# A change to a kernel

A Trainium2 kernel in raw Bass for eight cores. Each change is traced through the code before it is run; then its result is given, and at the end why.

## The inputs

From the reference program:

~~~python
D_MODEL = 1024
BATCH = 8
SEQ = 2048
DEPTH = 1
DEC_BATCH = 128
DEC_SEQ = 4
PAST_LEN = 16384
PAGE_SIZE = 128
N_META = 16
POOL_WINDOWS = (2, 4, 8, 16)
N_POOL_GROUPS = len(POOL_WINDOWS)
POOL_W = D_MODEL // 2
POOL_GC = POOL_W // N_POOL_GROUPS
POOL_BUF = max(POOL_WINDOWS) - 1
CONV_W = D_MODEL - POOL_W
CONV_HEADS = 4
CONV_K = 3
CONV_BUF = CONV_K - 1
MIX_W = POOL_W + CONV_W
IN_W = POOL_W + 3 * CONV_W
D_FF = 4 * D_MODEL
EPS = 1e-6
kernel_name = "hymba_pool_shortconv_decode_step"
def setup_inputs(seed: int = 0) -> dict:
    key = jax.random.key(seed)
    ks = jax.random.split(key, 16)
    f32 = jnp.float32
    n = lambda k, s, sc: jax.random.normal(k, s, f32) * sc
    return {
        "x_prompt": n(ks[0], (BATCH, SEQ, D_MODEL), 1.0),
        "x_sample": n(ks[1], (DEC_BATCH, DEC_SEQ, D_MODEL), 1.0),
        "state_pool": n(ks[2], (DEPTH, DEC_BATCH, POOL_BUF, POOL_W), 1.0),
        "state_conv": n(ks[3], (DEPTH, DEC_BATCH, CONV_BUF, CONV_W), 1.0),
        "meta_tokens": n(ks[4], (N_META, D_MODEL), 1.0),
        "norm1_g": 1.0 + n(ks[5], (DEPTH, D_MODEL), 0.05),
        "w_in": n(ks[6], (DEPTH, D_MODEL, IN_W), D_MODEL ** -0.5),
        "pool_w": n(ks[7], (DEPTH, N_POOL_GROUPS, POOL_GC, POOL_GC), POOL_GC ** -0.5),
        "pool_scale": 1.0 + n(ks[8], (DEPTH, POOL_W), 0.1),
        "conv_w": n(ks[9], (DEPTH, CONV_K, CONV_W), CONV_K ** -0.5),
        "w_out": n(ks[10], (DEPTH, MIX_W, D_MODEL), MIX_W ** -0.5),
        "norm2_g": 1.0 + n(ks[11], (DEPTH, D_MODEL), 0.05),
        "w1": n(ks[12], (DEPTH, D_MODEL, D_FF), D_MODEL ** -0.5),
        "w2": n(ks[13], (DEPTH, D_FF, D_MODEL), D_FF ** -0.5),
        "final_g": 1.0 + n(ks[14], (D_MODEL,), 0.05),
    }
~~~

## The kernel

This version passes the check below. Parts that the changes do not touch are left out, as marked.

~~~python
import contextlib
import numpy as np
import concourse.bass as bass
import concourse.mybir as mybir
from concourse.bass_utils import run_bass_kernel_spmd
F32 = mybir.dt.float32
BF16 = mybir.dt.bfloat16
U8 = mybir.dt.uint8
ALU = mybir.AluOpType
AF = mybir.ActivationFunctionType
N_CORES = 8
D = 1024
# ... lines 13 to 16 left out
NS = NSEQ_S * TS
# ... lines 18 to 20 left out
NG = len(PROMPT_COLS)
LAST = NG - 1
SKIP = tuple(NMETA if g == 0 else 0 for g in range(NG))
CSKIP = tuple(NMETA - 2 if g == 0 else 0 for g in range(NG))
SCOLS = tuple(NS if g == LAST else 0 for g in range(NG))
M_OUT = tuple(PROMPT_COLS[g] + SCOLS[g] for g in range(NG))
N_IN = tuple(SKIP[g] + M_OUT[g] for g in range(NG))
NB = max(N_IN)
H = 16
UL = H + max(PROMPT_COLS)
NBLK = 4
NSTEP = NBLK * NG
TM = M_OUT[LAST] // 2
UP7 = tuple(range(2, 19))
DOWN7 = tuple(range(1, 18))
DOWN8 = (0, 18)
DIFF3 = (2, 3, 4, 5, 6, 9, 14)
class Engine:
    def __init__(self, queue):
        self.queue = queue
        self.passed = {}
    def wait_ge(self, sem, count):
        if count > self.passed.get(id(sem), 0):
# ... lines 44 to 50 stand in the diff
        return nc.dram_tensor(name, list(shape), F32, kind="ExternalOutput").ap()
    xg = [din("x%d" % g, [4, 128, 1024] if g < 2 else [128, 8, N_IN[g]]) for g in range(NG)]
    cst_d = din("cst", [128, 40])
    sp_d = din("sp", [128, 4, 240])
    sc_d = din("sc", [128, 4, 32])
    win0_d = din("win0", [4, 128, 2, 4, 128])
    win_d = din("win", [3, 4, 128, 8, 128])
    pwt_d = din("pwt", [128, 4, 128])
    wout_d = din("wout", [2, 128, 4, 1024])
    w1_d = din("w1", [8, 128, 8, 512])
    w2_d = din("w2", [4, 4, 128, 8, 256])
    yg = [dout("y%d" % g, [4, 128, 2, M_OUT[g]] if g < LAST else [2, 2, 128, 4, TM]) for g in range(NG)]
    npp = dout("npp", [128, 4, 15])
# ... lines 64 to 70 stand in the diff
        if at is None:
            off = cur[0]
            cur[0] += (nbytes + 63) // 64 * 64
        else:
            off = at
        assert off + nbytes <= TOTAL, (off, nbytes)
        v = big[:, off:off + nbytes].bitcast(dt)
        if pattern:
            v = v.rearrange(pattern, **kw)
        return v
    X_OFF, X = [], []
# ... lines 82 to 100 left out
    WIN = [carve(8 * 512 * 2, BF16, "p (c k e) -> p c k e", c=4, k=8) for _ in range(4)]
    WOUT_OFF = cur[0]
    WOUT = carve(8 * 1024 * 2, BF16, "p (k e) -> p k e", k=8)
# ... lines 104 to 109 left out
    PT = [carve(UL * 4, F32) for _ in range(2)]
    R2_END = cur[0]
    MD_OFF = cur[0]
    MD = [carve(8 * NB * 2, BF16, "p (k n) -> p k n", k=8) for _ in range(2)]
    CV_OFF = cur[0]
    carve(4 * M_OUT[LAST] * 4, F32)
    CV0 = carve(2 * NB * 4, F32, "p (t n) -> p t n", t=2, at=CV_OFF)
    CV1 = carve(2 * NB * 4, F32, "p (t n) -> p t n", t=2, at=UBS_OFF)
    CVL = carve(4 * M_OUT[LAST] * 4, F32, "p (t n) -> p t n", t=4, at=CV_OFF)
    SQ_OFF = cur[0]
    SQ = [carve(2 * NB * 4, F32, "p (t n) -> p t n", t=2) for _ in range(2)]
    ACC = carve(2 * NB * 4, F32, "p (t n) -> p t n", t=2)
    HI_OFF = cur[0]
    HI = carve(NB * 2, BF16)
    LO = carve(NB * 2, BF16)
    RS = carve(NB * 4, F32)
    PWF = carve(512 * 4, F32, "p (g c) -> p g c", g=4, at=H2_OFF[4])
    PWS = carve(512 * 2, BF16, "p (g c) -> p g c", g=4, at=H2_OFF[4] + 2048)
    CT = carve(4 * NB * 4, F32, "p (c n) -> p c n", c=4, at=H2_OFF[2])
    STG = [carve(4096, F32, "p (k n) -> p k n", k=2, at=o) for o in [X_OFF[2] + 4096 * j for j in range(3)] + [X_OFF[3] + 8192]]
    U1 = carve(4 * UL * 4, F32, "p (c n) -> p c n", c=4, at=X_OFF[3])
# ... lines 131 to 137 stand in the diff
    assert A2_OFF[0] + 8 * NB * 2 <= R2_END and A2_OFF[0] >= R2 + 4 * UL * 4 + 4 * 304 * 4
    A2 = [carve(8 * NB * 2, BF16, "p (c n) -> p c n", c=8, at=o) for o in A2_OFF]
    MD1_OFF = MD_OFF + 8 * NB * 2
    WS1 = [{j: wtile(R2 + (3 * u + q) * 2048) for q, j in enumerate((1, 2, 4))} for u in range(2)]
    SPLIT = [carve(2 * 256 * 2, BF16, "p (k f) -> p k f", k=2, at=o) for o in (R2 + 16384, MD1_OFF + 6144)]
    WS2 = [{1: wtile(R2 + 12288), 2: wtile(R2 + 14336), 4: wtile(MD1_OFF)}, {1: wtile(MD1_OFF + 2048), 2: wtile(MD1_OFF + 4096)}]
    assert R2 + 16384 + 1024 <= A2_OFF[0] and MD1_OFF + 6144 + 1024 <= CV_OFF
    HALF = 4 * (NB // 2) * 2
    ASUM_OFF, XSUM_OFF, RT_OFF = CV_OFF, CV_OFF + 3 * HALF, CV_OFF + 6 * HALF
    RT = [carve(NB * 4, F32, at=RT_OFF + j * NB * 4) for j in range(4)]
    assert RT_OFF + 4 * NB * 4 <= cur[0]
    RB = [carve(2 * NB * 4, F32, "p (t n) -> p t n", t=2, at=MD1_OFF + i * 2 * NB * 4) for i in range(2)]
    S3L = [[wtile(R0 + (2 * layer + u) * 2048) for u in range(2)] for layer in range(2)]
    RBL = [carve(2 * NB * 4, F32, "p (t n) -> p t n", t=2, at=R0 + 8192 + i * 2 * NB * 4) for i in range(2)]
    SQL = [carve(2 * NB * 4, F32, "p (t n) -> p t n", t=2, at=H2_OFF[0] + i * 2 * NB * 4) for i in range(2)]
    ACCL = carve(2 * NB * 4, F32, "p (t n) -> p t n", t=2, at=H2_OFF[1])
    HIL, LOL = (carve(NB * 2, BF16, at=H2_OFF[1] + 2 * NB * 4 + i * NB * 2) for i in range(2))
    RSL = carve(NB * 4, F32, at=H2_OFF[1] + 2 * NB * 4 + 2 * NB * 2)
    assert 4 * NB * 4 <= 8 * N_IN[0] * 2 and 4 * NB * 4 <= 8 * N_IN[1] * 2
    HIN, LON = (carve(NB * 2, BF16, at=R0 + 8192 + i * NB * 2) for i in range(2))
    RSN = carve(NB * 4, F32, at=R0 + 8192 + 2 * NB * 2)
    def squares(v):
        n = M_OUT[v % 5]
        at = [H2_OFF[0], H2_OFF[0] + 2 * NB * 4, H2_OFF[1], H2_OFF[1] + 2 * NB * 4]
        if v == 11:
            at = [H2_OFF[2], at[2], H2_OFF[2] + 2 * NB * 4, at[3]]
        return [carve(2 * n * 4, F32, "p (t n) -> p t n", t=2, at=o) for o in at]
    TSQ = carve(2 * M_OUT[LAST] * 4, F32, "p (t n) -> p t n", t=2, at=RT_OFF)
    OUT = [carve(8 * TM * 4, F32, "p (k n) -> p k n", k=8, at=H2_OFF[2 + i]) for i in range(2)]
# ... lines 167 to 169 left out
    PSP = [psall[:, i * 1024:(i + 1) * 1024].rearrange("p (t n) -> p t n", t=2) for i in range(4)]
# ... lines 171 to 179 left out
    def ahalves(i):
        h = M_OUT[i % NG] // 2
        return [[A2[i % 2][:, 4 * k:4 * k + 4, c * h:(c + 1) * h] for c in range(2)] for k in range(2)]
    def sums_at(off, g):
        h = M_OUT[g] // 2
        return [carve(4 * h * 2, BF16, "p (k n) -> p k n", k=4, at=off + j * 4 * h * 2) for j in range(4 if g == LAST else 3)]
    def xsums(i):
        t = sums_at(XSUM_OFF, i % NG)
        return {1: t[0], 2: t[1], 4: t[2], 3: t[3] if i % NG == LAST else xhalves(i % NG)[0][1]}
    def asums(i):
        t = sums_at(ASUM_OFF, i % NG)
# ... lines 191 to 203 stand in the diff
    def stats(v):
        if v in (10, 11):
            return squares(v)[1:], squares(v)[0], HIN, LON, RSN
        return (SQ, ACC, HI, LO, RS) if v < 10 else (SQL, ACCL, HIL, LOL, RSL)
    def square_at(v, j):
        sq, acc, hi, lo, rs = stats(v)
        return acc if j == 0 else sq[j - 1] if v in (10, 11) else sq[j % 2]
    def four(kind, i):
        return [(kind, i, p) for p in range(4)]
    def two(kind, g):
        return [(kind, g, p) for p in range(2)]
# ... lines 215 to 218 left out
    for i in range(NSTEP - 3):
        ROUND += [("D", i, u) for u in range(2)] if i in DOWN7 else [("d", i, p) for p in DORDER[i]]
        ROUND += [("U", i + 2, u) for u in range(2)]
    ROUND += [("D", 17, u) for u in range(2)] + four("d", 18) + four("f", NSTEP - 1) + four("f", NSTEP)
# ... lines 223 to 225 left out
    for kind, g, p in ROUND:
# ... lines 227 to 242 left out
        elif kind == "f" and g in FPLACE:
# ... lines 244 to 249 left out
        reach[2 * q] = reach[2 * q + 1] = (TM if (kind, g) in (("f", NSTEP - 1), ("f", NSTEP)) else M_OUT[g % NG] if kind in "odf"
# ... lines 251 to 257 left out
    def downs(i):
        return 2 * sum(j < i for j in DOWN7)
# ... lines 260 to 278 left out
    def tail_pair(p):
        return PSP[(p + 1) % 2]
    def tail_squares(half, p):
        return (TSQ if p == 0 else SQL[p % 2])[:, :, half * TM:half * TM + TM]
    SQUARE_V = (0, 5, 76, 80)
    with contextlib.ExitStack() as st:
        def sem(name):
            return st.enter_context(nc.semaphore(name))
        cst_in, pwf_in, sp_in, sc_in = sem("cst_in"), sem("pwf_in"), sem("sp_in"), sem("sc_in")
        x_in = [[sem("x%d_%d_in" % (g, j)) for j in range(4)] if g < 2 else sem("x%d_in" % g) for g in range(NG)]
        win0_in = [sem("win0_%d_in" % j) for j in range(4)]
# ... lines 290 to 296 stand in the diff
        cast_v, cast_a = sem("cast_v"), sem("cast_a")
        u_full, c_full, h_full, b_full, o_full = sem("u_full"), sem("c_full"), sem("h_full"), sem("b_full"), sem("o_full")
        f_full, d_full, t_full, stat_full, fold_full = sem("f_full"), sem("d_full"), sem("t_full"), sem("stat_full"), sem("fold_full")
        u_out_v, u_out_a, us_out, c_out_v, c_out_a, cs_out = sem("u_out_v"), sem("u_out_a"), sem("us_out"), sem("c_out_v"), sem("c_out_a"), sem("cs_out")
        u_taken = sem("u_taken")
        z_done, y_done, x_mixed, relu_done, x_added = sem("z_done"), sem("y_done"), sem("x_mixed"), sem("relu_done"), sem("x_added")
        squared_v, squared_a = sem("squared_v"), sem("squared_a")
        up_full, up_last_full, down_full, down_last_full = sem("up_full"), sem("up_last_full"), sem("down_full"), sem("down_last_full")
        down_added, down_last_added, taken, made = sem("down_added"), sem("down_last_added"), sem("taken"), sem("made")
        seeded = sem("seeded")
        rectified, raised = sem("rectified"), sem("raised")
        w1_sum, w1_diff, w2_sum, w2_diff = sem("w1_sum"), sem("w1_diff"), sem("w2_sum"), sem("w2_diff")
        x_sum, x_diff, a_sum = sem("x_sum"), sem("x_diff"), sem("a_sum")
        u_halo, scan0_done, scan_done, ws_kept, pool0_done, pool_done, spool = (sem("u_halo"), sem("scan0_done"), sem("scan_done"), sem("ws_kept"),
                                                                                 sem("pool0_done"), sem("pool_done"), sem("spool"))
        tap = [sem("tap%d" % c) for c in range(4)]
        stap = [sem("stap%d" % c) for c in range(4)]
        z_halo = [sem("z_halo%d" % c) for c in range(4)]
        pws_set, wout_folded = sem("pws_set"), sem("wout_folded")
        sq_done, sum_chain, hi_done, ln_done, rs_done, applied = sem("sq_done"), sem("sum_chain"), sem("hi_done"), sem("ln_done"), sem("rs_done"), sem("applied")
        t_added, t_sq, t_sum, t_gain_a, t_gain_p, t_ln, t_rs, t_scaled = (sem("t_added"), sem("t_sq"), sem("t_sum"), sem("t_gain_a"), sem("t_gain_p"),
                                                                          sem("t_ln"), sem("t_rs"), sem("t_scaled"))
# ... lines 319 to 322 left out
        def downed(n, j):
            return (down_last_full, n) if j == 4 else (down_full, 6 * (n - 1) + ORDER[j])
# ... lines 325 to 334 left out
        def w2_ready(b, u, j):
            return (w2_diff, 2 * b + u + 1) if j == 3 else (w2_sum, 3 * (2 * b + u) + (1, 2, 4).index(j) + 1)
        def x_ready(i, j):
            return (x_diff, sum(v <= i for v in DIFF3)) if j == 3 else (x_sum, 3 * (ups(i) // 2) + (2, 1, 4).index(j) + 1)
        def a_ready(i, j):
            return a_sum, 4 * (downs(i) // 2) + (3, 2, 1, 4).index(j) + 1
        def emptied(kind, g, p, first=0):
# ... lines 342 to 344 left out
            if kind == "D":
                return added(downs(g) + p + 1, {1: 4, 5: 3, 2: 2}[first])
# ... lines 347 to 359 left out
        def squared(i, p):
            at = relus(i) + p
            on_v = sum(relus(v // 4) + v % 4 <= at for v in SQUARE_V)
            return (squared_v, on_v) if 4 * i + p in SQUARE_V else (squared_a, at + 1 - on_v)
# ... lines 364 to 369 left out
        def _(queue):
# ... lines 371 to 422 left out
        def _(queue):
# ... lines 424 to 428 left out
            def warm(n):
                for _ in range(n):
                    queue.matmul(out=PSP[2][:, 1, 0:128], lhsT=ONES, rhs=ONES, start=True, stop=True)
            def gained(g, k):
                if g == 0:
                    e.wait_ge(gained_v, k + 1)
                elif k in (1, 4, 6, 7):
# ... lines 436 to 438 left out
            def first_stat(j):
                e.wait_ge(first_sum, j + 1)
                ins = queue.matmul(out=PSP[3][:, 0, 0:N_IN[0]], lhsT=ONES32, rhs=SQ4[j][:, 0, 0:N_IN[0]], start=(j == 0), stop=(j == 3))
                if j == 3:
                    ins.then_inc(stat_full, 1)
# ... lines 444 to 446 left out
            def u_step(g, j):
# ... lines 448 to 450 left out
                for c in range(4):
                    ps = claim("u", g, c // 2) if j == 0 and c % 2 == 0 else PSP[pair("u", g, c // 2)]
                    for k in (2 * j, 2 * j + 1):
                        gained(g, k)
                        ins = queue.matmul(out=ps[:, c % 2, 0:N_IN[g]], lhsT=WIN0K[:, k, c, :], rhs=H2[g][:, k, :], start=(k == 0), stop=(k == 7))
                    if j == 3 and c % 2 == 1:
                        ins.then_inc(u_full, 1)
# ... lines 458 to 467 left out
            def fold(q):
# ... lines 469 to 474 left out
                for t in range(2):
                    ins = queue.matmul(out=PSP[3][:, t, :], lhsT=PWS[:, q, :], rhs=WOUT[:, q, t * 512:(t + 1) * 512], start=True, stop=True)
                ins.then_inc(fold_full, 1)
            def in_proj(kind, g, p, full, fold_at=None, stat_at=None, sum_at=None):
# ... lines 479 to 481 left out
                ps = claim(kind, g, p)
                for t in range(2):
# ... lines 484 to 486 left out
                    for k in range(8):
# ... lines 488 to 493 left out
                        ins = queue.matmul(out=ps[:, t, 0:n], lhsT=WIN0K[:, k, c, :] if q == 0 else WIN[q][:, c, k, :], rhs=H2[g][:, k, skip:],
# ... lines 495 to 497 left out
                ins.then_inc(full, 1)
            def mixed_chunk(g, k):
# ... lines 500 to 503 left out
                elif k < 4:
# ... lines 505 to 514 left out
            def out_proj(g, p, stat_at=None):
                n, m = M_OUT[g], MD[g % 2]
                order = (4, 5, 6, 7, 0, 1, 2, 3) if g == 0 else (4, 5, 0, 1, 2, 3, 6, 7)
                ps = claim("o", g, p)
                parts = (order[:6], order[6:]) if p == 0 else (order,)
                for part in parts:
                    for t in range(2):
                        d = 2 * p + t
                        for k in part:
# ... lines 524 to 526 left out
                            ins = queue.matmul(out=ps[:, t, 0:n], lhsT=WOUT[:, k, d * 128:(d + 1) * 128], rhs=m[:, k, 0:n],
                                               start=(k == order[0]), stop=(k == order[7]))
                ins.then_inc(o_full, 1)
            def up(i, p, stat_at=None):
                b, g = divmod(i, NG)
                n, h = M_OUT[g], p // 2
                ps = claim("f", i, p)
                e.wait_ge(w1_in[b % 2][h], 16 * (b // 2 + 1))
                for t in range(2):
                    f = 2 * (p % 2) + t
                    for k in range(8):
# ... lines 538 to 541 left out
                        ins = queue.matmul(out=ps[:, t, 0:n], lhsT=W1H[b % 2][h][:, k, f * 128:(f + 1) * 128], rhs=H2[g][:, k, SKIP[g]:],
                                           start=(k == 0), stop=(k == 7))
                ins.then_inc(f_full, 1)
# ... lines 545 to 548 left out
            def product(kind, i, u, j, first, w, x, done):
                h, out = M_OUT[i % NG] // 2, bank(kind, i, u, first)
                if j == 4:
                    widen((kind, i, u, 1), x)
                for t in range(2):
                    for k in range(4):
                        ins = queue.matmul(out=out[:, t * h:(t + 1) * h], lhsT=rows(w, k)[:, t * 128:(t + 1) * 128], rhs=x[:, k, 0:h],
                                           start=(j == first != 2 and t + k == 0), stop=(t == 1 and k == 3), skip_group_check=True)
                ins.then_inc(done, 1)
            def up_head(i, u):
                b, x, n = i // NG, xhalves(i % NG), ups(i) + u
                w, xs = w1q(b, u), xsums(i)
# ... lines 561 to 564 left out
                product("U", i, u, 1, 1, [w[0][0]], x[0][0], up_full)
# ... lines 566 to 569 left out
                product("U", i, u, 5, 5, w1s(b, u, 1), xs[1], up_full)
            def up_body(i, u, between=None):
                b, x, n = i // NG, xhalves(i % NG), ups(i) + u
                w, xs = w1q(b, u), xsums(i)
# ... lines 574 to 576 left out
                product("U", i, u, 6, 1, w1s(b, u, 2), xs[2], up_full)
                product("U", i, u, 2, 2, [w[0][1]], x[1][0], up_full)
                if between is not None:
                    between()
                e.wait_ge(*w1_ready(b, u, 4))
                e.wait_ge(*took(n + 1, 5))
                product("U", i, u, 3, 5, w1s(b, u, 4), x[1][1], up_full)
                e.wait_ge(*w1_ready(b, u, 3))
                e.wait_ge(*x_ready(i, 3))
                e.wait_ge(*took(n + 1, 6))
                product("U", i, u, 7, 1, w1s(b, u, 3), xs[3], up_full)
            def up_last(i, u):
                b, n = i // NG, ups(i) + u
                e.wait_ge(*x_ready(i, 4))
                e.wait_ge(*built(n + 1, 22))
# ... lines 592 to 605 stand in the diff
                e.wait_ge(*a_ready(i, 1))
# ... lines 607 to 613 stand in the diff
                product("D", i, u, 6, 1, w2s(b, u, 2), xs[2], down_full)
                product("D", i, u, 2, 2, [w[0][1]], x[1][0], down_full)
                e.wait_ge(*w2_ready(b, u, 4))
                e.wait_ge(*added(n + 1, 5))
                product("D", i, u, 3, 5, w2s(b, u, 4), x[1][1], down_full)
                e.wait_ge(*w2_ready(b, u, 3))
                e.wait_ge(*a_ready(i, 3))
# ... lines 621 to 641 stand in the diff
                ins.then_inc(d_full, 1)
            def tail_up(half, p):
                lo, h = half * TM, p // 2
                ps = claim("f", NSTEP - 1 + half, p)
                for t in range(2):
                    f = 2 * (p % 2) + t
                    for k in range(8):
                        ins = queue.matmul(out=ps[:, t, 0:TM], lhsT=W1H[1][h][:, k, f * 128:(f + 1) * 128], rhs=H2[LAST][:, k, lo:lo + TM],
                                           start=(k == 0), stop=(k == 7))
                ins.then_inc(f_full, 1)
            def tail_down(half, p, part=None):
                i = 4 * half + p
                if i < 2:
                    e.wait_ge(relu_done, relus(NSTEP) + (2, 4)[i])
                else:
                    e.wait_ge(t_added, i - 1)
                for t in range(2):
                    for f in range(8):
# ... lines 660 to 666 stand in the diff
                out = PSP[2][:, half, 0:TM]
                e.wait_ge(t_sum, (3, 4)[half])
                parts = (0, 2, 3) if half else (0,)
                for p in parts:
                    if p:
                        e.wait_ge(t_sq, 4 * half + p + 1)
                    for t in range(2):
                        ins = queue.matmul(out=out, lhsT=ONES32, rhs=tail_squares(half, p)[:, t, :], start=(p + t == 0), stop=(p == parts[-1] and t == 1))
                ins.then_inc(stat_full, 1)
            e.wait_ge(ones_set, 1)
            warm(90)
# ... lines 678 to 817 left out
        def pool0(e, queue, g):
            u, L = ubuf(g), H + PROMPT_COLS[g]
            u_there(e, g, 0)
            if g >= 2:
                e.wait_ge(o_full, 4 * (g - 2) + 4)
# ... lines 823 to 843 left out
        def free_a2(e, i, p):
# ... lines 845 to 852 left out
            elif i == 1:
                e.wait_ge(o_full, 20)
            else:
                before = min(i, NSTEP - 1) - 2
                if before in DOWN7:
                    e.wait_ge(down_last_full, downs(before + 1))
                else:
                    e.wait_ge(d_full, plain(before + 1))
        def rbuf(i, p):
            return (RB if i < 2 else RBL)[p % 2]
        def region_free(e):
            e.wait_ge(spool, 16)
            e.wait_ge(pool_done, 15)
            e.wait_ge(y_done, 10)
            for done in (npp_out, nps_out, ncp_out, ncs_out):
                e.wait_ge(done, 16)
        def weight_sum(queue, dst, w, s1, s2, j):
            (a11, a12), (a21, a22) = w
# ... lines 871 to 878 stand in the diff
                    e.wait_ge(d_full, DORDER[0].index(2 + u) + 1)
                elif b == NBLK - 1:
                    e.wait_ge(up_last_full, ups(NG * b))
            else:
                if b:
                    e.wait_ge(down_last_full, downs(NG * b - 1) + u + 1)
                else:
                    region_free(e)
                    for v in range(4):
                        e.wait_ge(*squared(1, v))
                if j > 1:
# ... lines 890 to 898 stand in the diff
        @block.vector
        def _(queue):
            e = Engine(queue)
            def gain(g, k):
                e.wait_ge(cst_in, 16)
                e.wait_ge(x_in[g][k // 2], 16)
                queue.tensor_scalar(out=H2[g][:, k:k + 1, :], in0=X[g][:, k:k + 1, :], scalar1=g1T[:, k:k + 1], scalar2=None, op0=ALU.mult).then_inc(gained_v, 1)
            def halves(g, j, sq, after=0):
                n = N_IN[g]
                t = SQ4[j]
                e.wait_ge(first_sq, sq)
# ... lines 910 to 947 left out
            def z_out(g, p):
                c0, lo, n = 2 * p, (0 if g == 0 else H) + CSKIP[g], PROMPT_COLS[g] + SKIP[g] - CSKIP[g]
                ps = PSP[pair("h", g, p)]
# ... lines 951 to 957 left out
                ins = queue.tensor_tensor(out=z, in0=ps[:, :, 0:n], in1=y, op=ALU.mult)
                if SCOLS[g]:
                    zs = ZBS[:, c0:c0 + 2, 32:96]
                    e.wait_ge(cs_out, p + 1)
                    ins = queue.tensor_tensor(out=zs, in0=ps[:, :, n:n + NS], in1=zs, op=ALU.mult)
                ins.then_inc(z_done, 1)
# ... lines 964 to 989 left out
            def pool(g, c):
                w, L, i = POOL_WIN[c], H + PROMPT_COLS[g], 3 * g + c - 1
                e.wait_ge(scan_done, i + 1)
                if g >= 2:
                    e.wait_ge(o_full, 4 * (g - 2) + 4)
                queue.scalar_tensor_tensor(out=MD[g % 2][:, c, 0:L - H], in0=ubuf(g)[:, c, H:L], scalar=-float(w), in1=PT[i % 2][:, H:L],
                                           op0=ALU.mult, op1=ALU.add).then_inc(pool_done, 1)
            def spool0():
                e.wait_ge(us_out, 1)
                e.wait_ge(sp_in, 16)
                e.wait_ge(o_full, 12)
# ... lines 1001 to 1016 left out
            def y_out_pair(g, p):
# ... lines 1018 to 1023 left out
                if g >= 2:
                    e.wait_ge(o_full, 4 * (g - 2) + 4)
                queue.tensor_tensor(out=MD[g % 2][:, 4 + c0:6 + c0, 0:n], in0=PSP[pair("b", g, p)][:, :, 0:n], in1=cvbuf(g, p)[:, :, 0:n], op=ALU.mult).then_inc(y_done, 1)
            def add_mixed(g, p):
                x = xcols(g, 2 * p, 2 * p + 2)
                e.wait_ge(o_full, 4 * g + p + 1)
# ... lines 1030 to 1035 left out
            def apply(v, k):
# ... lines 1037 to 1040 left out
                elif v == 4:
                    e.wait_ge(fold_full, 4)
                elif 5 <= v < 10:
# ... lines 1044 to 1048 left out
            def sum_w1(b, u, j):
# ... lines 1050 to 1053 left out
                if j == 3:
# ... lines 1055 to 1057 left out
                    elif b == NBLK - 1:
# ... lines 1059 to 1064 left out
                weight_sum(queue, w1s(b, u, j)[0], w1q(b, u), WS1[u][1], WS1[u][2], j).then_inc(w1_diff if j == 3 else w1_sum, 1)
# ... lines 1066 to 1069 left out
            def sum_x(i, j):
# ... lines 1071 to 1076 left out
                elif g < 2:
# ... lines 1078 to 1080 left out
                elif j != 3:
                    e.wait_ge(*x_ready(i, 2))
                column_sum(xhalves(g), xsums(i), j).then_inc(x_diff if j == 3 else x_sum, 1)
            def sum_a(i, j):
                for p in range(4):
                    hidden(e, i, p)
                n = downs(i) // 2
                if j == 3:
                    e.wait_ge(y_done, 10)
                else:
                    e.wait_ge(stat_full, 10)
                    if n:
                        e.wait_ge(down_last_full, 2 * n)
                    e.wait_ge(*a_ready(i, 3 if j == 2 else 2))
                column_sum(ahalves(i), asums(i), j).then_inc(a_sum, 1)
# ... lines 1096 to 1104 left out
            def add_down(i, u, j):
                g, h, n = i % NG, M_OUT[i % NG] // 2, downs(i) + u
# ... lines 1107 to 1111 left out
                queue.tensor_tensor(out=x, in0=bank("D", i, u, first).rearrange("p (t n) -> p t n", t=2), in1=x, op=ALU.add).then_inc(down_last_added if j == 4 else down_added, 1)
            def square(i, p, m, lo, n):
# ... lines 1114 to 1116 left out
                queue.tensor_tensor(out=A2[m][:, 2 * p:2 * p + 2, lo:lo + n], in0=r, in1=r, op=ALU.mult).then_inc(squared_v, 1)
            def tail_add(half, p):
                i = 4 * half + p
                x = X[LAST][:, 2 * p:2 * p + 2, half * TM:half * TM + TM]
                e.wait_ge(t_full, i + 1)
                queue.tensor_tensor(out=x, in0=tail_pair(p)[:, :, 0:TM], in1=x, op=ALU.add).then_inc(t_added, 1)
            def tail_scale(half, j):
# ... lines 1124 to 1128 left out
                queue.tensor_tensor(out=y, in0=y, in1=PSP[2][:, half, 0:TM].unsqueeze(1).to_broadcast([128, 4, TM]), op=ALU.mult).then_inc(t_scaled, 1)
            queue.memset(ONES, 1.0 / D).then_inc(ones_set, 1)
            queue.memset(ONES32, 1.0 / D).then_inc(ones32_set, 1)
# ... lines 1132 to 1368 left out
            def down_first(i):
# ... lines 1370 to 1393 left out
                add_down(i, 0, 4)
                add_down(i, 1, 6)
                if i == 17:
                    apply(10, 5)
                    apply(10, 6)
                elif i < 16:
                    sum_x(i + 2, 1)
                add_down(i, 1, 2)
                add_down(i, 1, 3)
                if i % NG == 3:
                    sum_w1(b + 1, 0, 3)
# ... lines 1405 to 1427 stand in the diff
            for i in range(NSTEP - 3):
                b, last = i // NG, i % NG == LAST
                if i == 0:
                    sum_w1(0, 0, 3)
                    sum_w1(0, 1, 3)
                    add_mlp(0, 0)
                    for k in range(3):
                        apply(9, k)
                    sum_x(2, 3)
                    sum_x(2, 2)
                    add_mlp(0, 2)
# ... lines 1439 to 1444 left out
                    sum_w2(e, queue, 0, 0, 1)
                    sum_x(2, 4)
                    add_mlp(0, 3)
                    sum_w2(e, queue, 0, 0, 2)
                    sum_w2(e, queue, 0, 0, 4)
                    sum_w2(e, queue, 0, 0, 3)
# ... lines 1451 to 1474 left out
                    sum_x(i + 3, 3)
                if i % NG == 3:
                    sum_w1(b + 1, 1, 2)
                    sum_w1(b + 1, 1, 4)
                    sum_w1(b + 1, 1, 3)
                if i == 0:
                    for j in (1, 2, 4, 3):
                        sum_w2(e, queue, 0, 1, j)
                if i + 1 in DOWN7:
                    sum_a(i + 1, 1)
                    sum_a(i + 1, 4)
# ... lines 1486 to 1492 stand in the diff
                    sum_w1(b + 1, 0, 2)
            down_first(17)
            fold_sum(e, queue, 11)
            apply(10, 7)
            add_down(17, 1, 4)
            low_part(e, queue, 11)
            add_mlp(18, 0)
            apply(11, 0)
            apply(11, 1)
            add_mlp(18, 1)
            for k in range(2, 5):
# ... lines 1504 to 1511 left out
            square(19, 0, 1, 0, TM)
# ... lines 1513 to 1515 left out
            square(20, 0, 1, TM, TM)
# ... lines 1517 to 1541 left out
        def _(queue):
# ... lines 1543 to 1568 left out
            def sq(v, j):
# ... lines 1570 to 1572 left out
                elif v < 10:
                    e.wait_ge(x_mixed, 4 * g + j + 1)
                elif 15 + g in DOWN8:
# ... lines 1576 to 1578 left out
                else:
                    e.wait_ge(*added(downs(15 + g) + j % 2 + 1, 3 if j < 2 else 4))
                if v == 2 and j < 3:
                    e.wait_ge(stat_full, 2)
                elif v == 11:
# ... lines 1584 to 1586 left out
                elif v == 12 and j < 3:
                    e.wait_ge(sum_chain, chain(11) + 3)
                elif j == 3 and v != 10:
                    e.wait_ge(sum_chain, chain(v) + 1)
                elif v != 10:
# ... lines 1592 to 1633 left out
            def u_out(g, p):
                c0, n = 2 * p, PROMPT_COLS[g]
                ps = PSP[pair("u", g, p)]
# ... lines 1637 to 1642 left out
                queue.copy(out=UB[:, c0:c0 + 2, H:H + n], in_=ps[:, :, 0:n]).then_inc(u_out_a, 1)
                if SCOLS[g]:
                    e.wait_ge(y_done, 8)
                    queue.copy(out=UBS[:, c0:c0 + 2, 240:304], in_=ps[:, :, n:n + NS]).then_inc(us_out, 1)
            def c_out(g, p):
                c0, n = 2 * p, PROMPT_COLS[g]
                ps = PSP[pair("c", g, p)]
# ... lines 1650 to 1652 left out
                queue.copy(out=ZB[:, c0:c0 + 2, H:H + n], in_=ps[:, :, 0:n]).then_inc(c_out_a, 1)
                if SCOLS[g]:
                    queue.copy(out=ZBS[:, c0:c0 + 2, 32:96], in_=ps[:, :, n:n + NS]).then_inc(cs_out, 1)
# ... lines 1656 to 1666 left out
            def relu(i, p, n):
                e.wait_ge(f_full, firsts(i) + p + 1)
                if i == 0:
                    e.wait_ge(o_full, 16)
# ... lines 1671 to 1675 left out
            def square(i, p, m, lo, n):
                e.wait_ge(relu_done, relus(i) + p + 1)
                free_a2(e, i, p)
                queue.activation(out=A2[m][:, 2 * p:2 * p + 2, lo:lo + n], in_=rbuf(i, p)[:, :, 0:n], func=AF.Square).then_inc(squared_a, 1)
# ... lines 1680 to 1700 left out
            def seed(i, u):
                e.wait_ge(*downed(downs(i) + u + 1, 1))
                for before in BEFORE["D", i, u, 2]:
                    e.wait_ge(*emptied(*before))
                queue.copy(out=bank("D", i, u, 2), in_=bank("D", i, u, 1)).then_inc(seeded, 1)
            def lifted_from(i, u, q):
                return bank("U", i, u, 1 if q == 21 else 2) if q in (21, 11) else kept(u, {12: 6, 22: 5}[q])[:, 0:M_OUT[i % NG]]
            def rectify(i, u, q):
# ... lines 1709 to 1711 left out
                elif q == 11:
# ... lines 1713 to 1716 left out
            def raise_(i, u, q):
# ... lines 1718 to 1722 left out
                out = A2[i % 2][:, 4 * f + 2 * u:4 * f + 2 * u + 2, c * h:(c + 1) * h]
# ... lines 1724 to 1757 left out
            def tail_square(half, p):
# ... lines 1759 to 1766 left out
                queue.activation(out=tail_squares(half, p), in_=X[LAST][:, 2 * p:2 * p + 2, half * TM:half * TM + TM], func=AF.Square).then_inc(t_sq, 1)
            def tail_gain(half, k):
                e.wait_ge(t_added, 4 * half + k // 2 + 1)
                queue.activation(out=OUT[half][:, k:k + 1, :], in_=X[LAST][:, k:k + 1, half * TM:half * TM + TM], func=AF.Copy, scale=fgT[:, k:k + 1]).then_inc(t_gain_a, 1)
            def tail_log(half):
                e.wait_ge(stat_full, 15 + half)
                e.wait_ge(*(t_rs, 1) if half else (rs_done, 16))
                queue.activation(out=RS[:, 0:TM], in_=PSP[2][:, half, 0:TM], func=AF.Ln, bias=EPS).then_inc(t_ln, 1)
            def tail_rms(half):
                e.wait_ge(t_ln, half + 1)
                queue.activation(out=PSP[2][:, half, 0:TM], in_=RS[:, 0:TM], func=AF.Exp, scale=-0.5).then_inc(t_rs, 1)
# ... lines 1778 to 1963 left out
            relu(19, 0, TM)
# ... lines 1965 to 1967 left out
            relu(19, 1, TM)
            sq(13, 3)
            square(19, 1, 1, 0, TM)
            for p in (2, 3):
                relu(19, p, TM)
                square(19, p, 1, 0, TM)
            relu(20, 0, TM)
            relu(20, 1, TM)
            square(20, 1, 1, TM, TM)
            relu(20, 2, TM)
            square(20, 2, 1, TM, TM)
            high(13)
            relu(20, 3, TM)
            square(20, 3, 1, TM, TM)
# ... lines 1982 to 2005 left out
        def _(queue):
            e = Engine(queue)
            e.wait_ge(x_in[1][0], 16)
            for q in range(1, 4):
                for c in range(4):
                    queue.dma_start(out=WIN[q][:, c:c + 1], in_=win_d[q - 1, c:c + 1].rearrange("c p k e -> p c k e")).then_inc(win_in[q][c], 16)
            for j in range(2):
                queue.dma_start(out=WOUT[:, 4 * j:4 * j + 4, :], in_=wout_d[j]).then_inc(wout_in[j], 16)
            def load_w1(b, h):
                if b == 0:
                    e.wait_ge(*((u_full, 10), (c_full, 10))[h])
                elif b == 1:
                    e.wait_ge(*((h_full, 10), (b_full, 10))[h])
# ... lines 2019 to 2031 stand in the diff
                total = tail_squares(half, 0)
                queue.tensor_tensor(out=total, in0=total, in1=tail_squares(half, p), op=ALU.add).then_inc(t_sum, 1)
            def tail_gain(k):
                e.wait_ge(t_added, 4 + k // 2 + 1)
                queue.tensor_scalar(out=OUT[1][:, k:k + 1, :], in0=X[LAST][:, k:k + 1, TM:2 * TM], scalar1=fgT[:, k:k + 1], scalar2=None, op0=ALU.mult).then_inc(t_gain_p, 1)
            pool0(e, queue, 0)
            pool0(e, queue, 1)
            conv_rms(e, queue, 0, 0)
            conv_rms(e, queue, 0, 2)
            conv_rms(e, queue, 0, 3)
# ... lines 2042 to 2049 left out
            low_part(e, queue, 4)
            load_w1(0, 0)
            load_w1(0, 1)
            add_squares(e, queue, 7, 3)
            fold_sum(e, queue, 7)
            low_part(e, queue, 7)
            add_squares(e, queue, 8, 1)
            spool_add(e, queue, 3, 0)
            add_squares(e, queue, 8, 2)
            spool_add(e, queue, 3, 1)
            add_squares(e, queue, 8, 3)
# ... lines 2061 to 2074 stand in the diff
            e.wait_ge(*built(ups(18) + 2, 22))
            for v in (11, 12, 13):
                for j in range(1, 4):
                    add_squares(e, queue, v, j)
            fold_sum(e, queue, 13)
            for p in range(1, 4):
                tail_sum(0, p)
            tail_sum(1, 1)
            for k in range(4, 8):
                tail_gain(k)
    return nc
def kernel(x_prompt, x_sample, state_pool, state_conv, meta_tokens, norm1_g, w_in, pool_w, pool_scale, conv_w,
# ... lines 2087 to 2104 left out
    for c in range(N_CORES):
        m = dict(shared)
        sl = slice(c * NSEQ_S, (c + 1) * NSEQ_S)
        xs = x_sample[sl].transpose(1, 0, 2).reshape(NS, D)
        cols = np.concatenate([meta, x_prompt[c], xs], axis=0)
        at = 0
        for g in range(NG):
            x = feat(cols[at:at + N_IN[g]])
            m["x%d" % g] = f(np.pad(x.reshape(128, 4, 2 * N_IN[g]).transpose(1, 0, 2), ((0, 0), (0, 0), (0, 1024 - 2 * N_IN[g])))) if g < 2 else x
            at += N_IN[g]
# ... lines 2115 to 2122 left out
    y_prompt = np.empty((N_CORES, SEQ, D), np.float32)
    y_sample = np.empty((N_CORES * NSEQ_S, TS, D), np.float32)
# ... lines 2125 to 2128 left out
    for c in range(N_CORES):
# ... lines 2130 to 2133 left out
        y_sample[sl] = y[SEQ:].reshape(TS, NSEQ_S, D).transpose(1, 0, 2)
# ... lines 2135 to 2139 left out
~~~

## The check

Each version is built for the chip and then run in the instruction-level simulator with its race detector on. The run must end, and the outputs must be finite and agree with the reference within bounds. A version can fail by a data race, a semaphore race, a deadlock, NaN or inf, wrong values, a read of memory that it has not written, or a refusal by the build. The simulator fills memory that was never written with NaN and refuses most reads of bytes that still belong to an earlier tile.

## Change 1, to the kernel above

~~~diff
--- before.py
+++ after.py
@@ -44,7 +44,7 @@
             self.queue.wait_ge(sem, count)
             self.passed[id(sem)] = count
 def build_nc():
-    nc = bass.Bass("TRN2", target_bir_lowering=False)
+    nc = bass.Bass("TRN2", target_bir_lowering=False, dynamic_dma_scratch_size=8192)
     def din(name, shape):
         return nc.dram_tensor(name, list(shape), F32, kind="ExternalInput").ap()
     def dout(name, shape):
@@ -64,7 +64,7 @@
     ncp = dout("ncp", [128, 4, 2])
     nps = dout("nps", [128, 4, 240])
     ncs = dout("ncs", [128, 4, 32])
-    TOTAL = 212736
+    TOTAL = 220928
     big = nc.alloc_sbuf_tensor("big", [128, TOTAL], U8)
     cur = [0]
     def carve(nbytes, dt, pattern=None, at=None, **kw):
@@ -131,7 +131,9 @@
     assert 4 * NB * 4 <= 8 * N_IN[2] * 2 and 4 * UL * 4 <= 8192 <= 8 * N_IN[3] * 4 - 4096
     RSD = [[carve(NB * 4, F32, at=X_OFF[4] + (2 * g + j) * NB * 4) for j in range(2)] for g in range(2)]
     W1H = [[carve(8 * 512 * 2, BF16, "p (k f) -> p k f", k=8, at=R0 + (2 * i + h) * 8192) for h in range(2)] for i in range(2)]
-    W2B = carve(8 * 1024 * 2, BF16, "p (o c d) -> p o c d", o=4, c=8, at=WOUT_OFF)
+    W2S = [carve(8 * 256 * 2, BF16, "p (c d) -> p c d", c=8, at=WOUT_OFF + p * 4096) for p in range(4)]
+    W2S += [carve(8 * 256 * 2, BF16, "p (c d) -> p c d", c=8) for _ in range(2)]
+    W2_AT = ((0, 1, 2, 3), (4, 0, 5, 2), (1, 4, 3, 5), (0, 1, 2, 3))
     def wtile(off):
         return carve(4 * 256 * 2, BF16, "p (k f) -> p k f", k=4, at=off)
     A2_OFF = (R2 + 18176, MD_OFF)
@@ -191,13 +193,15 @@
         return {1: t[0], 2: t[1], 4: t[2], 3: ahalves(i)[0][1]}
     def w1q(b, u):
         return [[W1H[b % 2][h][:, 4 * k:4 * k + 4, 256 * u:256 * u + 256] for k in range(2)] for h in range(2)]
-    def w2q(u):
-        return [[W2B[:, 2 * h + u, 4 * k:4 * k + 4, :] for k in range(2)] for h in range(2)]
+    def w2p(b, p):
+        return W2S[W2_AT[b][p]]
+    def w2q(b, u):
+        return [[w2p(b, 2 * h + u)[:, 4 * k:4 * k + 4, :] for k in range(2)] for h in range(2)]
     def w1s(b, u, j):
         return [WS1[u][j] if j != 3 else w1q(b, u)[1][0] if b < NBLK - 1 else S3L[0][u]]
     def w2s(b, u, j):
         if j == 3:
-            return [w2q(u)[1][0] if b < NBLK - 1 else S3L[1][u]]
+            return [w2q(b, u)[1][0] if b < NBLK - 1 else S3L[1][u]]
         return SPLIT if (u, j) == (1, 4) else [WS2[u][j]]
     def rows(pieces, k):
         return pieces[0][:, k, :] if len(pieces) == 1 else pieces[k // 2][:, k % 2, :]
@@ -290,7 +294,7 @@
         win_in = [None] + [[sem("win%d_%d_in" % (q, c)) for c in range(4)] for q in range(1, 4)]
         wout_in = [sem("wout%d_in" % j) for j in range(2)]
         w1_in = [[sem("w1_%d_%d_in" % (i, h)) for h in range(2)] for i in range(2)]
-        w2_in = [sem("w2_%d_in" % p) for p in range(4)]
+        w2_in = [[sem("w2_%d_%d_in" % (i, p)) for p in range(4)] for i in range(2)]
         npp_out, nps_out, ncp_out, ncs_out, y_out = sem("npp_out"), sem("nps_out"), sem("ncp_out"), sem("ncs_out"), sem("y_out")
         ones_set, ones32_set, zero_set, psc_set = sem("ones_set"), sem("ones32_set"), sem("zero_set"), sem("psc_set")
         gained_v, gained_a, first_sq, first_sum = sem("gained_v"), sem("gained_a"), sem("first_sq"), sem("first_sum")
@@ -592,14 +596,14 @@
                 product("U", i, u, 4, 1, [w1q(b, u)[1][1]], xsums(i)[4], up_last_full)
             def down_head(i, u):
                 b, x = i // NG, ahalves(i)
-                w, xs = w2q(u), asums(i)
-                e.wait_ge(w2_in[u], 16 * (b + 1))
+                w, xs = w2q(b, u), asums(i)
+                e.wait_ge(w2_in[b % 2][u], 16 * (b // 2 + 1))
                 for p in range(4):
                     hidden(e, i, p)
                 for before in BEFORE["D", i, u, 1]:
                     e.wait_ge(*emptied(*before))
                 product("D", i, u, 1, 1, [w[0][0]], x[0][0], down_full)
-                e.wait_ge(w2_in[2 + u], 16 * (b + 1))
+                e.wait_ge(w2_in[b % 2][2 + u], 16 * (b // 2 + 1))
                 for before in BEFORE["D", i, u, 5]:
                     e.wait_ge(*emptied(*before))
                 e.wait_ge(*w2_ready(b, u, 1))
@@ -607,7 +611,7 @@
                 product("D", i, u, 5, 5, w2s(b, u, 1), xs[1], down_full)
             def down_body(i, u):
                 b, x, n = i // NG, ahalves(i), downs(i) + u
-                w, xs = w2q(u), asums(i)
+                w, xs = w2q(b, u), asums(i)
                 e.wait_ge(*w2_ready(b, u, 2))
                 e.wait_ge(*a_ready(i, 2))
                 e.wait_ge(seeded, n + 1)
@@ -621,21 +625,21 @@
                 e.wait_ge(*added(n + 1, 6))
                 product("D", i, u, 7, 1, w2s(b, u, 3), xs[3], down_full)
             def down_last(i, u):
-                n = downs(i) + u
+                b, n = i // NG, downs(i) + u
                 e.wait_ge(*a_ready(i, 4))
                 e.wait_ge(*added(n + 1, 7))
-                product("D", i, u, 4, 1, [w2q(u)[1][1]], asums(i)[4], down_last_full)
+                product("D", i, u, 4, 1, [w2q(b, u)[1][1]], asums(i)[4], down_last_full)
             def down(i, p, last=None):
                 b, g = divmod(i, NG)
                 n = M_OUT[g]
                 ps = claim("d", i, p)
-                e.wait_ge(w2_in[p], 16 * (b + 1))
+                e.wait_ge(w2_in[b % 2][p], 16 * (b // 2 + 1))
                 for t in range(2):
                     for f in range(8):
                         hidden(e, i, f // 2)
                         if (t, f) == (1, 7):
                             widen(("d", i, p), A2[i % 2])
-                        ins = queue.matmul(out=ps[:, t, 0:n], lhsT=W2B[:, p, f, t * 128:(t + 1) * 128], rhs=A2[i % 2][:, f, 0:n],
+                        ins = queue.matmul(out=ps[:, t, 0:n], lhsT=w2p(b, p)[:, f, t * 128:(t + 1) * 128], rhs=A2[i % 2][:, f, 0:n],
                                            start=(f == 0), stop=(f == 7))
                     if t == 0 and last is not None:
                         last()
@@ -660,7 +664,7 @@
                         hidden(e, NSTEP - 1 + half, f // 2)
                         if part is not None and (t, f) == part:
                             tail_stat(0)
-                        ins = queue.matmul(out=tail_pair(p)[:, t, 0:TM], lhsT=W2B[:, p, f, t * 128:(t + 1) * 128], rhs=A2[1][:, f, half * TM:half * TM + TM],
+                        ins = queue.matmul(out=tail_pair(p)[:, t, 0:TM], lhsT=w2p(NBLK - 1, p)[:, f, t * 128:(t + 1) * 128], rhs=A2[1][:, f, half * TM:half * TM + TM],
                                            start=(f == 0), stop=(f == 7))
                 ins.then_inc(t_full, 1)
             def tail_stat(half):
@@ -871,8 +875,8 @@
             p, q, op = {1: (a21, a22, ALU.add), 2: (s1, a11, ALU.subtract), 4: (a12, s2, ALU.subtract), 3: (a11, a21, ALU.subtract)}[j]
             return queue.tensor_tensor(out=dst, in0=p, in1=q, op=op)
         def sum_w2(e, queue, b, u, j):
-            e.wait_ge(w2_in[u], 16 * (b + 1))
-            e.wait_ge(w2_in[2 + u], 16 * (b + 1))
+            e.wait_ge(w2_in[b % 2][u], 16 * (b // 2 + 1))
+            e.wait_ge(w2_in[b % 2][2 + u], 16 * (b // 2 + 1))
             if j == 3:
                 e.wait_ge(*w2_ready(b, u, 1))
                 if b == 0:
@@ -890,9 +894,9 @@
                     e.wait_ge(*w2_ready(b, u, j // 2))
             pieces = w2s(b, u, j)
             if len(pieces) == 1:
-                weight_sum(queue, pieces[0], w2q(u), WS2[u][1], WS2[u][2], j).then_inc(w2_diff if j == 3 else w2_sum, 1)
+                weight_sum(queue, pieces[0], w2q(b, u), WS2[u][1], WS2[u][2], j).then_inc(w2_diff if j == 3 else w2_sum, 1)
             else:
-                (a11, a12), (a21, a22) = w2q(u)
+                (a11, a12), (a21, a22) = w2q(b, u)
                 for k in range(2):
                     ins = queue.tensor_tensor(out=pieces[k], in0=a12[:, 2 * k:2 * k + 2, :], in1=WS2[u][2][:, 2 * k:2 * k + 2, :], op=ALU.subtract)
                 ins.then_inc(w2_sum, 1)
@@ -1405,23 +1409,20 @@
                 add_down(i, 1, 7)
             def border_down(i):
                 b = i // NG
-                sum_w2(e, queue, b, 0, 2)
-                sum_w2(e, queue, b, 0, 4)
+                sum_w2(e, queue, b, 1, 1)
                 add_down(i, 0, 5)
-                sum_w2(e, queue, b, 0, 3)
                 add_down(i, 0, 6)
                 sum_x(i + 2, 2)
                 add_down(i, 0, 2)
+                sum_w2(e, queue, b, 1, 2)
                 add_down(i, 0, 3)
-                sum_w2(e, queue, b, 1, 1)
                 add_down(i, 0, 7)
-                sum_w2(e, queue, b, 1, 2)
+                sum_w2(e, queue, b, 1, 4)
                 add_down(i, 1, 5)
-                sum_w2(e, queue, b, 1, 4)
+                sum_w2(e, queue, b, 1, 3)
                 add_down(i, 0, 4)
                 add_down(i, 1, 6)
                 sum_x(i + 2, 1)
-                sum_w2(e, queue, b, 1, 3)
                 add_down(i, 1, 2)
                 add_down(i, 1, 3)
                 add_down(i, 1, 7)
@@ -1486,7 +1487,8 @@
                 if i % NG == 2 and b < NBLK - 1:
                     sum_w1(b + 1, 0, 1)
                 if i + 1 in (5, 10, 15):
-                    sum_w2(e, queue, b + 1, 0, 1)
+                    for j in (1, 2, 4, 3):
+                        sum_w2(e, queue, b + 1, 0, j)
                 make(i + 2, 1, 12)
                 make(i + 2, 1, 22)
                 if i % NG == 2 and b < NBLK - 1:
@@ -2019,13 +2021,15 @@
                 else:
                     e.wait_ge(up_last_full, ups(NG * (b - 1)))
                 queue.dma_start(out=W1H[b % 2][h], in_=w1_d[2 * b + h]).then_inc(w1_in[b % 2][h], 16)
-            def load_w2(b):
-                for p in (0, 2, 1, 3):
-                    if b == 0:
-                        e.wait_ge(o_full, 20)
-                    else:
-                        e.wait_ge(down_last_full, downs(NG * b - 1) + p % 2 + 1)
-                    queue.dma_start(out=W2B[:, p], in_=w2_d[b, p]).then_inc(w2_in[p], 16)
+            def load_w2(b, u):
+                if b == 0:
+                    e.wait_ge(o_full, 20)
+                elif b == 1 and u == 0:
+                    e.wait_ge(w2_in[0][3], 16)
+                else:
+                    e.wait_ge(down_last_full, downs(NG * (b - 1 + u) - 1) + 2 - u)
+                for p in (u, 2 + u):
+                    queue.dma_start(out=w2p(b, p), in_=w2_d[b, p]).then_inc(w2_in[b % 2][p], 16)
             def tail_sum(half, p):
                 e.wait_ge(t_sq, 4 * half + p + 1)
                 e.wait_ge(t_sum, 3 * half + p - 1)
@@ -2061,14 +2065,18 @@
             load_w1(1, 0)
             load_w1(1, 1)
             add_squares(e, queue, 9, 1)
-            load_w2(0)
+            load_w2(0, 0)
+            load_w2(0, 1)
+            load_w2(1, 0)
             load_w1(2, 0)
             load_w1(2, 1)
-            load_w2(1)
+            load_w2(1, 1)
+            load_w2(2, 0)
             load_w1(3, 0)
             load_w1(3, 1)
-            load_w2(2)
-            load_w2(3)
+            load_w2(2, 1)
+            load_w2(3, 0)
+            load_w2(3, 1)
             e.wait_ge(*x_ready(18, 1))
             for j in range(1, 4):
                 add_squares(e, queue, 10, j)
~~~

### Trace

1. Hunks in order.
- `bass.Bass`: DMA scratch set to 8192. `TOTAL`: 212736 to 220928.
- `W2B` becomes six 4096-byte slots `W2S`, four at `WOUT_OFF` and two freshly carved, mapped by `W2_AT`.
- `w2p`, `w2q(b, u)`, `w2s`: block now selects the slot.
- `w2_in`: four semaphores become 2 x 4, by block parity.
- `down_head`, `down_body`, `down_last`, `down`, `tail_down`: new waits and operands.
- `sum_w2`: new waits and sources.
- `border_down`: the u=0 sums leave, the u=1 sums move earlier.
- Main DVE loop, i = 4, 9, 14: all four u=0 sums of the next block.
- `load_w2(b, u)`: new waits. Pool's load order is split by u.

2. Space, in bytes. A partition has 224 KiB = 229376. Before: after the 16384 of scratch about 212,800 are usable, and 212736 leaves about 100. Now: after the 8192 of scratch about 221,000 are usable, and 220928 leaves the same. `TOTAL` grows by 8192, exactly two carves of 8*256*2 = 4096, each a multiple of 64. If the old cursor fitted 212736 (itself a multiple of 64), the new one fits. The later assert `RT_OFF + 4 * NB * 4 <= cur[0]` becomes looser, so could RT run into slot 4? Neither `RT_OFF` nor `NB` changes, and RT ended below the old cursor, which is where slot 4 begins. Disjoint.

3. Is the halved scratch enough for Pool's DMAs? The Trainium skill's DMA page says SWDGE rings live in that carveout and gives 9 read and 9 write descriptors per engine for a 128-partition transfer. The longest unpaced run is the 14 WIN/WOUT loads, about 126 per engine and side at that shape. At 16 bytes each that is about 2 KB per engine and side, or 64 KiB over 16 engines and both sides, against 8192 x 32 = 256 KiB over the ring partitions. The exact ring layout is not stated, so a small doubt stays.

4. Slots 0 to 3. The old `W2B[:, p]` was 8*256 bf16 at `WOUT_OFF + p*4096`; `W2S[p]` has the same bytes and shape. Block 0 maps (0,1,2,3), and its load still waits `o_full` 20, in order p = 0, 2, 1, 3.

5. Slot reuse, with u=0 meaning p 0,2 and u=1 meaning p 1,3. NG is 5.
- Block 1, u=0: slots 4,5, never used before.
- Block 1, u=1: slots 0,2, held by block 0 u=0.
- Block 2, u=0: slots 1,3, block 0 u=1.
- Block 2, u=1: slots 4,5, block 1 u=0.
- Block 3, u=0: slots 0,2, block 1 u=1.
- Block 3, u=1: slots 1,3, block 2 u=0.

The wait is `downs(NG * (b - 1 + u) - 1) + 2 - u`. (1,1): downs(4)+1 = 7, the u=0 last product of i=4. (2,0): downs(4)+2 = 8, u=1 of i=4. (2,1): downs(9)+1 = 17. (3,0): 18. (3,1): downs(14)+1 = 27. Each names the half that held the slot. The off-by-one suspicion on `2 - u` finds nothing.

6. Does that count cover every reader? `down_last` is the final product of its half, and the TensorE page of the Trainium skill has MATMULs complete in program order, so products 1, 5, 6, 2, 3, 7 are finished, as are the plain reads of i=0. VectorE's reads in `sum_w2` precede the products that wait on `w2_ready`, so the chain VectorE to PE to Pool holds.

7. Parity counts: `16 * (b // 2 + 1)` gives 16, 16, 32, 32. Could a block 2 increment meet a block 0 wait? It is issued only after `down_last_full` 8 or 17, after PE and VectorE passed their block 0 waits. Pool's own wait on `w2_in[0][3]` precedes the second increment in its queue. Ordered.

8. Pool order for deadlock: (0,0), (0,1), (1,0), w1(2), (1,1), (2,0), w1(3), (2,1), (3,0), (3,1). (1,0) waits only for a DMA already issued. w1(2) waits `up_last_full` ups(5) = 6. (2,0) needs 8, from i=4, and stands before w1(3), first used at i=15. Nothing waits on a later Pool entry.

9. Early u=0 sums at i=4. `sum_w2(1,0,1)` stood there already, waiting `down_last_full` 7; its loads in slots 4,5 now come sooner. j=2 and j=4 add waits only on VectorE's own `w2_sum`. They overwrite `WS2[0][2]` and `WS2[0][4]`, last read by products 6 and 3 of (4,0), issued before the seventh `down_last`. Covered by the same wait.

10. j=3. In blocks 1 and 2 it writes a21 in place; does anyone need the original later? `sum_w2` waits `w2_ready(b, u, 1)` for s1, product 7 wants the difference, and no plain down occurs there. In block 3 the target is `S3L[1][0]` at R0+4096, inside `W1H[0][0]`, so block 2's ups must be over. The wait is `up_last_full` ups(15) = 26. At loop i=14 the round order puts U(14) two rounds back, so the earlier position neither races nor stalls.

11. `border_down(5)`: `sum_w2(1,1,1)` now precedes `add_down(5, 0, 5)`. It waits `down_last_full` 8 and the slot 0,2 loads, which wait 7. Could down_last(4,1) sit behind a PE wait for that add? `down_last` waits `a_ready` and `added(n+1, 7)` of i=4, the first served in the i=3 round and the second in the i=4 round. PE's interleaving lines are left out, but ROUND has D4, U6, D5, and the in-order adds of i=4 come first. No printed cycle appears. The later sums wait on loads, `down_last_full` and own counts alone, and j=3 in block 3 adds `up_last_full` 26.

12. Counters: `w2_sum` still runs (b,0) 1,2,4 then (b,1) 1,2,4, and `w2_diff` (b,0) then (b,1), agreeing with `w2_ready`. The u=1 tiles and `SPLIT` wait for `down_last_full` 8 as before.

13. Tail: block 3 maps (0,1,2,3). `down(18, p)` waits 32 on every `w2_in[1][p]`, ahead of `tail_down` on the same queue. `down_last` now defines `b` before using it. Four more semaphores stay below the 256 on the core, of which some are reserved, in the printed list.

14. Weighing. No certain fault is found. The riskiest new access is the load of block 1 u=1 into slots 0,2 while block 0's u=1 half may still run in slots 1,3; the `down_last_full` 7 wait closes it. Remaining doubts are the scratch size and PE's unseen interleaving around `border_down`. The forecast is a pass.

Verdict before the run: it passes the check (chance of passing: 85 in 100).

### Result

The version passed the check. It also gave the right result on a Trainium2 chip.

## Why change 1 passed

A near version failed with a semaphore race:

~~~text
SemaphoreRace: DVE (I-7188) waits for semaphore $137 w2_0_in >= 32, which can be met by Pool (I-9528) (incremented it to 32) and also by Pool (I-9537) (incremented it to 48): on hardware the wait may pass after either.
~~~

From that version to this one:

~~~diff
--- before.py
+++ after.py
@@ -295,5 +295,5 @@
         wout_in = [sem("wout%d_in" % j) for j in range(2)]
         w1_in = [[sem("w1_%d_%d_in" % (i, h)) for h in range(2)] for i in range(2)]
-        w2_in = [sem("w2_%d_in" % p) for p in range(4)]
+        w2_in = [[sem("w2_%d_%d_in" % (i, p)) for p in range(4)] for i in range(2)]
         npp_out, nps_out, ncp_out, ncs_out, y_out = sem("npp_out"), sem("nps_out"), sem("ncp_out"), sem("ncs_out"), sem("y_out")
         ones_set, ones32_set, zero_set, psc_set = sem("ones_set"), sem("ones32_set"), sem("zero_set"), sem("psc_set")
@@ -598,5 +598,5 @@
                 b, x = i // NG, ahalves(i)
                 w, xs = w2q(b, u), asums(i)
-                e.wait_ge(w2_in[u], 16 * (b + 1))
+                e.wait_ge(w2_in[b % 2][u], 16 * (b // 2 + 1))
                 for p in range(4):
                     hidden(e, i, p)
@@ -604,5 +604,5 @@
                     e.wait_ge(*emptied(*before))
                 product("D", i, u, 1, 1, [w[0][0]], x[0][0], down_full)
-                e.wait_ge(w2_in[2 + u], 16 * (b + 1))
+                e.wait_ge(w2_in[b % 2][2 + u], 16 * (b // 2 + 1))
                 for before in BEFORE["D", i, u, 5]:
                     e.wait_ge(*emptied(*before))
@@ -634,5 +634,5 @@
                 n = M_OUT[g]
                 ps = claim("d", i, p)
-                e.wait_ge(w2_in[p], 16 * (b + 1))
+                e.wait_ge(w2_in[b % 2][p], 16 * (b // 2 + 1))
                 for t in range(2):
                     for f in range(8):
@@ -876,6 +876,6 @@
             return queue.tensor_tensor(out=dst, in0=p, in1=q, op=op)
         def sum_w2(e, queue, b, u, j):
-            e.wait_ge(w2_in[u], 16 * (b + 1))
-            e.wait_ge(w2_in[2 + u], 16 * (b + 1))
+            e.wait_ge(w2_in[b % 2][u], 16 * (b // 2 + 1))
+            e.wait_ge(w2_in[b % 2][2 + u], 16 * (b // 2 + 1))
             if j == 3:
                 e.wait_ge(*w2_ready(b, u, 1))
@@ -2026,9 +2026,9 @@
                     e.wait_ge(o_full, 20)
                 elif b == 1 and u == 0:
-                    e.wait_ge(w2_in[3], 16)
+                    e.wait_ge(w2_in[0][3], 16)
                 else:
                     e.wait_ge(down_last_full, downs(NG * (b - 1 + u) - 1) + 2 - u)
                 for p in (u, 2 + u):
-                    queue.dma_start(out=w2p(b, p), in_=w2_d[b, p]).then_inc(w2_in[p], 16)
+                    queue.dma_start(out=w2p(b, p), in_=w2_d[b, p]).then_inc(w2_in[b % 2][p], 16)
             def tail_sum(half, p):
                 e.wait_ge(t_sq, 4 * half + p + 1)
~~~

The place most easily broken is the semaphore, not the slot. `load_w2(2, 0)` waits only for `down_last_full` 8, from i=4. VectorE's first block 1 read, `sum_w2(e, queue, b + 1, 0, j)`, comes at loop i=4 and waits for 7, so nothing makes Pool's block 2 load wait for VectorE's block 1 wait, or for the increments of block 1's load that this wait counts.

In the near version both blocks raised one semaphore. `e.wait_ge(w2_in[u], 16 * (b + 1))` asked for 32 and the block 2 load could already have made it 48. That is the message: `w2_0_in >= 32`, met by I-9528 and I-9537. Only the p=0 loads raise that semaphore, 16 for each block in order, so the increments to 32 and 48 are those of blocks 1 and 2. The rule comes from the message. The DMA page adds that two DMAs in flight on one semaphore can fill each other's count.

`w2_in[b % 2][u]` with `16 * (b // 2 + 1)` puts block 2 on block 0's semaphore. Its load needs `down_last_full` 8, and block 0's products run only after the `w2_in` and `w2_ready` waits, so every block 0 wait has passed. Block 3's loads, at 18 and 27, follow block 1's waits in the same way. Pool's wait on `w2_in[0][3]` precedes the `load_w2(2, 1)` that raises it again.

The trace in hindsight. The forecast was right. Step 7 decided it: it asked whether a later block's increment could meet an earlier block's wait and closed that by parity and `down_last_full` 8 or 17. It spelled out blocks 0 and 2 only; for blocks 1 and 3 the counts are 18 and 27. Step 8 is false in "first used at i=15": `sum_w1(b + 1, 0, 1)` runs at loop i=12 with b=2 and reads block 3's W1 through `w1q`. This is harmless, since `load_w2(2, 0)` needs only i=4. The slot waits 7, 8, 17, 18, 27 recount correctly. Step 3's ring estimate and step 11's PE interleaving rested on a guess and left-out lines; the simulator and the chip run settle both for this program.

To carry over. When extra buffers let a load be issued a block earlier, check its completion semaphore as well as its slot: the next DMA that raises that semaphore must be ordered after every wait for the earlier count, or after the increments which that count includes, or the two blocks need separate semaphores.
